# A change to a kernel

A Trainium2 kernel in raw Bass. Each change is traced through the code before it is run; then its result is given, and at the end why.

## The inputs

From the reference program:

~~~python
D_MODEL = 1024
BATCH = 1
SEQ = 512
DEPTH = 2
HEAD_DIM = 64
D_MIX = D_MODEL
HA = (D_MIX // 2) // (2 * HEAD_DIM)
HB = (D_MIX // 4) // HEAD_DIM
HC = (D_MIX // 4) // HEAD_DIM
WA = HA * 2 * HEAD_DIM
WB = HB * HEAD_DIM
WC = HC * HEAD_DIM
ROT_DIM = HEAD_DIM // 4
ROPE_THETA = 500000.0
Q_BLOCK = 128
LN_EPS = 1e-5
SUBLN_EPS = 1e-5
DEEPNORM_ALPHA = (2 * DEPTH) ** 0.25
DEEPNORM_BETA = (8 * DEPTH) ** -0.25
SPLIT_SIZES = (WA, WA, WA, WA, WB, WB, WB, HB, WB, WC, WC, WC, WC)
VALUE_SEGMENTS = (2, 6, 11)
D_IN = sum(SPLIT_SIZES)
SPLIT_POINTS = tuple(int(v) for v in np.cumsum(SPLIT_SIZES)[:-1])
DEPTH_2 = 1
A_HEADS = 4
A_HEAD_DIM = 128
IDX_HEADS = 8
IDX_DIM = 64
TOPK_MAX = 256
B_HEADS = 4
B_KEY_DIM = 128
B_VAL_DIM = 128
B_CHUNK = 64
C_HEADS = 4
C_Q_RANK = 384
C_KV_RANK = 256
C_NOPE = 128
C_ROPE = 64
C_V = 128
ROPE_THETA_2 = 10000.0
REL_BUCKETS = 32
REL_MAX_DIST = 128
D_FF = -(-8 * D_MODEL // (3 * 256)) * 256
QBLOCK = 128
EPS = 1e-6
N_BRANCH = 3
def setup_inputs(seed=0):
    out = dict(first_inputs(seed))
    for name, value in second_inputs(seed + 1).items():
        if name != "x":
            out[name + "_2"] = value
    return out
def setup_inputs(seed=0):
    import zlib
    import numpy as np
    out = dict(_drawn_inputs(seed))
    spreads = {}
    factors = {'b_forget': 51.825,
     'lambda_q1': 4.075,
     'lambda_q2': 3.062,
     'lambda_k2': 4.246,
     'subln_g': 8.0,
     'mla_q_norm_2': 8.0,
     'mla_kv_norm_2': 8.0,
     'hgrn_out_norm_2': 8.0,
     'attn_norm_2': 4.074,
     'ffn_norm_2': 5.291}
    for name, (base, spread) in spreads.items():
        noise = np.random.default_rng([zlib.crc32(name.encode()), seed]).standard_normal(out[name].shape)
        drawn = base * np.exp(spread * noise) if base else spread * noise
        out[name] = __import__('jax').numpy.asarray(drawn.astype(out[name].dtype))
    for name, factor in factors.items():
        out[name] = (out[name] * factor).astype(out[name].dtype)
    return out
~~~

## The kernel

This version passes the check below. Parts that the changes do not touch are left out, as marked.

~~~python
import math
from contextlib import ExitStack
import numpy as np
import concourse.bass as bass
from concourse import mybir
F32 = mybir.dt.float32
F32R = mybir.dt.float32r
BF16 = mybir.dt.bfloat16
I32 = mybir.dt.int32
U8 = mybir.dt.uint8
ACT = mybir.ActivationFunctionType
ALU = mybir.AluOpType
AX = mybir.AxisListType.X
P = 128
S = 512
NT = S // P
D = 1024
KD = D // P
DEPTH = 2
HD = 64
# ... lines 21 to 24 left out
PIECE = 4 * KD * P
# ... lines 26 to 30 left out
SHARED_AT, SHARED_END = 4 * SLOT, 4 * SLOT + 4 * KD * S
TAIL_RING = 9
RINGS_TAIL = [PIECE * i for i in range(TAIL_RING)], [PIECE * (TAIL_RING + i) for i in range(TAIL_RING)]
# ... lines 34 to 37 left out
LEVELS = 6
CHUNK = 64
DRAIN = 4
EXP_AND_LN = "natural_log_exp_and_others"
NCH = S // CHUNK
# ... lines 43 to 50 left out
(XQ, XK, XV, IQ, IK, IW, HQ, HF, HI, HG, MQ, MKV, MPE, GATE) = (
    0, 512, 640, 768, 1280, 1344, 1352, 1864, 2376, 2888, 3400, 3784, 4040, 4104)
# ... lines 53 to 89 left out
    for lv in range(LEVELS):
# ... lines 91 to 111 left out
N_GATES = 24
N_DOWN = KF // 2
EARLY = 8
IDX_SCALE = HD ** -0.5 * IDX_HEADS ** -0.5
# ... lines 116 to 122 left out
def split_two_pi():
    rest, parts = 2 * math.pi, []
    for bits in (8, 11):
        unit = 2.0 ** (math.floor(math.log2(rest)) - bits + 1)
# ... lines 127 to 137 left out
def plan(only_block1=False):
    steps, groups, slabs, pieces, items, units = [], [], [], [], [], []
    def slab(name, K=KD, cols=P, wide=False, split=True, **kw):
        n = 4 if wide else 1
        i = len(slabs)
        slabs.append(dict(name=name, K=K, cols=cols, wide=wide, split=split, last=None, first=None, pieces=[], each=K // n,
                          **kw))
        for q in range(n):
            at = {}
            for ring, on in zip(("raw", "high"), state["rings"]):
                if ring == "raw" or split:
                    at[ring] = on[state[ring] % len(on)]
                    state[ring] += 1
            slabs[i]["pieces"].append(len(pieces))
            elements = K * cols // n
            pieces.append(dict(slab=i, q=q, size=PIECE if "gate" in kw else 4 * elements, n=elements, split=split, after=state["after"],
                               raw=at["raw"], high=at.get("high")))
        return i
    def group(kind, slab=None, **kw):
        g = len(groups)
        groups.append(dict(kind=kind, slab=slab, g=g, **kw))
        if slab is not None:
            used(slab, g)
            if state["mid"] and kw.get("K") == KD:
                steps.append(("half", g))
                groups[g]["cut"] = 6 if kw.get("src") == "y" else KD // 2
                state["mid"]()
        if not kw.get("late"):
            steps.append(("group", g))
        return g
    def used(i, seq):
# ... lines 169 to 172 left out
    state = dict(lo=0, n=0, fin=0, rings=RINGS_1, raw=0, high=0, after=("ln_in", 1), bias=0, squared=None, mid=None,
                 rounds=[])
    def new_rings(rings):
        state["rings"], state["raw"], state["high"] = rings, 0, 0
    tables = [(h, t) for h in range(4) for t in range(-1, NT)]
    def rounds(n):
        for _ in range(min(n, len(state["rounds"]))):
            steps.append(("topk", state["rounds"].pop(0)))
    def tick():
        n = state["n"]
        for name, lag in stages:
            if state["lo"] <= n - lag < len(items):
                it = items[n - lag]
                if (it["kind"] == "I" and lag >= 2) or (name == "soft3" and it["kind"] != "C"):
                    continue
                steps.append((name, n - lag))
                if name == "soft2" and it["kind"] == "I" and it["head"] == IDX_HEADS - 1:
                    state["rounds"].extend((it["tile"], r) for r in range(TOPK // 8))
        rounds(2)
        if state["bias"] < len(tables) and n < len(items) and items[n]["kind"] == "I":
            h, t = tables[state["bias"]]
            if t < 0:
                state["shifted"] = group("bias_rows", head=h)
            else:
                steps.append(("bias_ends", group("bias", head=h, tile=t, rows=state["shifted"])))
            state["bias"] += 1
        if state["squared"] is not None:
            group("meansq", unit=state["squared"])
            steps.append(("fin2", state["squared"]))
            state["squared"] = None
        while state["fin"] < len(units) and units[state["fin"]]["last"] <= n - DRAIN:
            u = state["fin"]
            steps.append(("fin", u))
            if units[u]["kind"] == "A":
                state["squared"] = u
            state["fin"] += 1
        state["n"] += 1
    def flush():
# ... lines 211 to 213 left out
    def add_items(its):
        for it in its:
            it["n"] = len(items)
            items.append(it)
            if it.get("unit") is not None:
                units[it["unit"]]["last"] = it["n"]
    def weave(jobs, new_items):
        base = len(items)
        add_items(new_items)
        due = dict(done=0, credit=0.0, gain=0.0)
        def ticks(most):
            due["credit"] = min(due["credit"] + due["gain"], 3.0)
            while due["credit"] >= 1 and most and state["n"] < len(items) + DRAIN \
                    and (state["n"] >= len(items) or items[state["n"]]["after"] <= due["done"]):
                tick()
                due["credit"] -= 1
                most -= 1
        def between():
            if items[min(state["n"], len(items) - 1)]["kind"] in "BC" and state["squared"] is None:
                ticks(1)
        for fn, weight, needs in jobs:
            while state["n"] < base + needs:
                tick()
            due["gain"] = weight * RATES[items[min(state["n"], len(items) - 1)]["kind"]] / 2
            state["mid"] = between if items[min(state["n"], len(items) - 1)]["kind"] in "BC" else None
            if state["mid"] is None:
                due["credit"] += due["gain"]
            fn()
# ... lines 242 to 247 stand in the diff
    def wide_tiles(i, tiles, **kw):
        for t in tiles:
            group("T", i, N=512, K=KD, tile=t, **kw)
    values = {}
# ... lines 252 to 264 left out
    for l in range(DEPTH):
# ... lines 266 to 271 left out
        def rope_raw(h, i, l=l, raws=raws):
            raws[i] = group("F", slab("ak" if i else "aq", c0=128 * h, layer=l), K=KD, dst=("raw", i),
                            scale=HD ** -0.5 if i == 0 else 1.0, layer=l)
# ... lines 275 to 282 left out
        jobs = []
# ... lines 284 to 286 left out
        hold = {}
# ... lines 288 to 301 left out
        def bqk(c, i, l=l):
            group("F", slab("bqk", c0=256 * i + 128 * c, layer=l), K=KD, dst=("qk", 2 * c + i),
                  scale=HD ** -0.5 if i == 0 else 1.0, layer=l)
# ... lines 305 to 307 left out
        def cqk(c, i, l=l):
            group("F", slab("cqk", c0=256 * i + 128 * c, layer=l), K=KD, dst=("qk", 4 + 2 * c + i),
                  scale=HD ** -0.5 if i == 0 else 1.0, layer=l)
# ... lines 311 to 313 left out
        def gate(c, l=l):
            g = group("gate", slab("ag" if c < 4 else "bgcg", c0=128 * (c % 4), layer=l), K=KD, chunk=c, layer=l,
                      first=c >= 6)
# ... lines 317 to 321 left out
        its = []
# ... lines 323 to 327 left out
        for kind, base in (("B", 0), ("C", 2)):
            for c in range(2):
                units.append(dict(kind=kind, chunk=4 + base + c, layer=l))
                for e in range(2):
                    for t in range(NT):
                        its.append(dict(kind=kind, head=2 * c + e, tile=t, K=P * (t + 1), maps=1,
                                        unit=len(units) - 1, rows=(64 * e, 64),
# ... lines 335 to 352 left out
        wide_tiles(wo, (2, 3), dst=("resid", 0), src="y", layer=l)
# ... lines 354 to 375 left out
        else:
# ... lines 377 to 397 left out
            turn_rows(2, layer=l, norm=2)
            norm(3)
            mixer_values(1)
            sparse_values(2)
            turn_rows(3, layer=l, norm=3)
            mixer_values(2)
# ... lines 404 to 410 stand in the diff
def place_splits(steps, groups, slabs, pieces):
    def meets(a, b, size_a, size_b):
        return a is not None and b is not None and a < b + size_b and b < a + size_a
    for i, p in enumerate(pieces):
        for ring in ("raw", "high"):
            p["free_" + ring] = max((slabs[o["slab"]]["last"] for o in pieces[:i] if any(
# ... lines 417 to 419 left out
    for k, (op, arg) in enumerate(steps):
# ... lines 421 to 428 left out
    behind, before, n = {}, -1, 0
    for i, p in enumerate(pieces):
# ... lines 431 to 436 left out
        while steps[k + 1][0] not in ("group", "half", "down"):
            k += 1
        assert k < at[slabs[p["slab"]]["first"]]
        behind.setdefault(k, []).append(("split", i))
        before = k
    out = []
    for k, st in enumerate(steps):
# ... lines 444 to 450 stand in the diff
    for c in range(4):
        group("F", slab("iq", c0=128 * c), K=KD, dst=("qk", 4 + c), scale=1.0)
    steps.append(("sines", 0))
    group("F", slab("ik"), K=KD, dst=("ik", 0), scale=1.0)
    new_rings(RINGS_FRONT)
    hold, rot = {}, {}
# ... lines 457 to 464 left out
    jobs = [(lambda: from_rest("ak2", 0, ("ak", 0)), 1, 0)]
    for c in range(4):
        jobs.append((lambda c=c: from_rest("saq", c, ("qk", c)), 1, 0))
    for c in range(3):
        jobs.append((lambda c=c: latents_q(c), 1, 0))
    for c in range(2):
        jobs.append((lambda c=c: from_rest("mkv", c, ("ckv", c)), 1, 0))
    jobs.append((kpe, 1, 0))
    its = [dict(kind="I", head=h, tile=t, K=P * (t + 1), maps=1, unit=None, after=0)
           for t in range(NT - 1, 0, -1) for h in range(IDX_HEADS)]
# ... lines 475 to 481 stand in the diff
    hgrn_q(0)
    rounds(2)
    group("sumsq", what="cq", K=3)
    steps.append(("squares", "ckv"))
    steps.append(("latent", "cq"))
    hgrn_f(0)
# ... lines 488 to 506 left out
    rounds(len(state["rounds"]))
    s_kv = slab("kvb", K=2, cols=512, split=False, what=0)
    for h in range(4):
        group("F", s_kv, c0=128 * h, K=2, src="ckv", dst=("kn", h), scale=1.0)
        if h == 0:
            steps.extend([("hg_gate_d", (0, 1)), ("hg_diff", (0, 0))])
# ... lines 513 to 592 stand in the diff
            units.append(dict(kind=kind, chunk=h, layer=l))
# ... lines 594 to 612 stand in the diff
                steps.append(("split_x", ("mix", c - 1, 1)))
    steps.append(("split_x", ("mix", 7, 1)))
    for half in range(2):
        wo = slab("wo2", wide=True, cols=512, half=half)
        last = half == 1
        for t in range(NT + last):
# ... lines 619 to 631 left out
    assert max(k for k, st in enumerate(steps) if st[0] == "masked") < first_sparse
# ... lines 633 to 658 left out
    for op, arg in steps:
# ... lines 660 to 741 left out
                arg["groups"] = resid2[arg["tile"]]
# ... lines 743 to 762 left out
def two_blocks(nc, a, out, only_block1=False):
    pl = plan(only_block1)
    steps, groups, slabs, pieces, items, units = (
# ... lines 766 to 780 left out
    with ExitStack() as ctx:
# ... lines 782 to 788 left out
        W = sb("weights", [P, POOL_SLOTS * SLOT // 4])
        qk = sb("qk", [P, 8, S])
# ... lines 791 to 794 left out
        E = sb("E", [P, 2, 2, S])
# ... lines 796 to 854 left out
        keep = sb("chunk_keep", [P, S], BF16)
        akT, avv, ikT = X2[:, 0, :], X2[:, 1, :].rearrange("p (t n) -> p t n", t=NT), X2[:, 2, :]
        iw = col(NT * IDX_HEADS).rearrange("p (t h) -> p t h", h=IDX_HEADS)
        m8, ss, dec = col(8), col(2), col(NCH)
        mq_g, mkv_g, out_g, lbx, lbs = col(3), col(2), col(1), col(4), col(4)
        log_lb, l1p, oml, l1a = col(4), col(4), col(4), col(4)
        X = W[:, SHARED_AT // 4:SHARED_END // 4].rearrange("p (c n) -> p c n", n=S)
# ... lines 862 to 869 stand in the diff
        nz = [z[:, :], L[:, :, :].rearrange("p a n -> p (a n)")]
        final_3 = over("final_3", bias_at + 4 * KD * S, [P, D], F32)
        assert 4 * (KD * S + D) <= 4 * 4 * OFF[NT]
        final = nz + [hT[:, 6:8, :].rearrange("p a n -> p (a n)"), final_3[:, :]]
# ... lines 874 to 884 left out
        gate_e = sb("gate_logs", [P, S])
# ... lines 886 to 915 left out
        group_full = sem("group_full")
# ... lines 917 to 933 left out
        sig_ln, sig_min, sig_done = (
# ... lines 935 to 944 left out
        hg_act, hg_dve, hg_diff, hg_exp, hg_ready = (
# ... lines 946 to 949 left out
        mix_done, down_full, hg_ready0 = sem("mix_done"), sem("down_full"), sem("hgrn_cleared")
# ... lines 951 to 965 left out
        def passed_token(eng, wait_group, token):
            what, n = token
# ... lines 968 to 975 left out
        def columns(s_):
            name, c0 = s_["name"], s_.get("c0", 0)
# ... lines 978 to 1032 left out
        def consumed(eng, seq):
            if seq >= len(groups):
                eng.wait_ge(down_full, seq - len(groups) + 1)
            elif seq >= 0:
                eng.wait_ge(group_full, seq + 1)
        last_B = [max((n for n, it in enumerate(items) if it["kind"] == "B" and units[it["unit"]]["layer"] == l))
                  for l in range(DEPTH)]
        first_B = min(soft1_at[n] for n, it in enumerate(items) if it["kind"] == "B")
        last_C = max(n for n, it in enumerate(items) if it["kind"] == "C")
        last_M = max((n for n, it in enumerate(items) if it["kind"] == "M"), default=None)
# ... lines 1043 to 1049 stand in the diff
        n_gated = sum(gr["kind"] == "gate" and not gr["first"] for gr in groups)
# ... lines 1051 to 1056 stand in the diff
        hq_group = [gr["g"] for gr in groups if (gr.get("dst") or ("",))[0] == "hq"]
        puts = sorted(level_group.values())
        arg_prev_put = dict(zip(puts[1:], puts[:-1]))
        block = ctx.enter_context(nc.Block())
        @block.sync
        def _(sp):
# ... lines 1063 to 1090 left out
            for i, p in enumerate(pieces):
# ... lines 1092 to 1096 left out
                if p["after"][0] == "tail" and p["raw"] < SHARED_END and p["raw"] + p["size"] > SHARED_AT:
                    sp.wait_ge(group_full, last_hgrn + 1)
# ... lines 1099 to 1116 left out
        def _(pool):
# ... lines 1118 to 1165 left out
        def _(pe):
# ... lines 1167 to 1177 left out
            for op, arg in steps:
# ... lines 1179 to 1181 left out
                elif op in ("group", "half"):
                    gr = groups[arg]
                    g, kind = arg, gr["kind"]
                    ps, _ = bank_of(g)
                    if g >= PROJ_BANKS:
                        wait_group(g - PROJ_BANKS)
                    if gr["slab"] is not None:
# ... lines 1189 to 1204 left out
                        for k in range(begin, end):
# ... lines 1206 to 1208 left out
                            for j, (buf, ring, x_) in enumerate(terms):
                                w_ = weight_at(buf, gr["slab"], k, ring)
                                first, last = k == 0 and j == 0, k == K - 1 and j == len(terms) - 1
# ... lines 1212 to 1215 left out
                                else:
                                    c0 = gr.get("c0", 0)
                                    mm = nc.tensor.matmul(ps[:, :], w_[:, c0:c0 + P], x_[:, k, :],
                                                          start=first, stop=last)
                        if op == "group":
                            mm.then_inc(group_full, 1)
                    elif kind == "swap":
                        wait_group(gr["raw"])
                        nc.tensor.matmul(ps[:, :], cn(f"swap{gr['table'] + 1}"), raw[:, gr["ring"], :],
                                         start=True, stop=True).then_inc(group_full, 1)
                    elif kind == "spread_cum":
                        pe.wait_ge(cum_done, gr["nth"])
                        h = gr["head"]
                        nc.tensor.matmul(ps[:, :], cn("ident")[0:4, h:h + 1].to_broadcast([4, P]), cum,
                                         start=True, stop=True).then_inc(group_full, 1)
                    elif kind == "bias_table":
                        nc.tensor.matmul(ps[0:4, 0:2 * P], table_in[0:REL_BUCKETS, :], z[0:REL_BUCKETS, 2 * P + S:STAGED_Z],
                                         start=True, stop=True).then_inc(group_full, 1)
                    elif kind == "bias_rows":
                        pe.wait_ge(bias_ready, 1)
                        pe.wait_ge(table_loaded, 16)
                        nc.tensor.matmul(ps[:, :], circulant[:, gr["head"], :], onehot_back,
                                         start=True, stop=True).then_inc(group_full, 1)
                    elif kind == "bias":
                        wait_group(gr["rows"])
                        t = gr["tile"]
                        nc.tensor.matmul(ps[:, 0:P * (t + 1)], shifted[:, t * P:(t + 1) * P], onehot[:, 0:P * (t + 1)],
                                         start=True, stop=True).then_inc(group_full, 1)
                    elif kind == "turn_cum":
# ... lines 1245 to 1247 left out
                        mm.then_inc(group_full, 1)
                    elif kind in ("meansq", "hg_meansq"):
                        if kind == "meansq":
                            pe.wait_ge(sq_done, gr["nth"])
                        else:
                            pe.wait_ge(hg_sq, gr["head"] + 1)
                        nc.tensor.matmul(ps[:, :], cn("ones"), tg[:, 1, :],
                                         start=True, stop=True).then_inc(group_full, 1)
                    elif kind == "sumsq":
                        pe.wait_ge(lat_sq, 1 if gr["what"] == "cq" else 2)
# ... lines 1258 to 1260 left out
                        mm.then_inc(group_full, 1)
                    elif kind == "to_hT":
# ... lines 1263 to 1271 left out
                            mm = nc.tensor.transpose(ps[:, j * P:(j + 1) * P], row[:, k * P:(k + 1) * P], cn("ident"))
                        mm.then_inc(group_full, 1)
                    elif kind == "hg_attn":
                        h, lv = gr["head"], gr["level"]
# ... lines 1276 to 1282 stand in the diff
                        for i in range(NT):
                            r = slice(i * P, (i + 1) * P)
                            mm = nc.tensor.matmul(ps[:, r], kk[:, r], qq[:, r], start=True, stop=True)
                        mm.then_inc(group_full, 1)
                    elif kind == "hg_turn":
                        pe.wait_ge(hg_kd, gr["head"] + 1)
# ... lines 1289 to 1291 left out
                        mm.then_inc(group_full, 1)
                    elif kind == "hg_state":
                        wait_group(turn_group[gr["head"]])
# ... lines 1295 to 1302 left out
                        mm.then_inc(group_full, 1)
                    elif kind == "hg_out":
# ... lines 1305 to 1314 left out
                        mm.then_inc(group_full, 1)
# ... lines 1316 to 1355 left out
                            mm = nc.tensor.matmul(ps[:, 0:K], qk[:, it["head"], tq], akT[:, 0:K], start=True, stop=True)
# ... lines 1357 to 1371 left out
                    u, t, i = it["unit"], it["tile"], turned_at[arg] - 1
# ... lines 1373 to 1406 left out
        def _(act):
# ... lines 1408 to 1410 left out
            def link(ins):
                act.wait_ge(act_step, step.on(ins))
            def log1p_exp_abs(dst, src, **kw):
                link(nc.scalar.activation(dst, src, ACT.Abs, **kw))
                link(nc.scalar.activation(dst, dst, ACT.Exp, scale=-1.0))
                return nc.scalar.activation(dst, dst, ACT.Ln, bias=1.0)
            def root(dst, src, n, which):
                link(nc.scalar.activation(dst, src, ACT.Ln, scale=1.0 / n, bias=eps[:, which:which + 1]))
                return nc.scalar.activation(dst, dst, ACT.Exp, scale=-0.5)
            nc.scalar.preload_act_table_set(EXP_AND_LN)
# ... lines 1421 to 1427 stand in the diff
                    act.wait_ge(prep, N_PREP)
                elif op == "group":
                    gr = groups[arg]
                    g, kind = arg, gr["kind"]
# ... lines 1432 to 1436 left out
                    act.wait_ge(group_full, g + 1)
# ... lines 1438 to 1440 left out
                    elif kind == "T" and dst[0] == "av":
                        nc.scalar.activation(avv[:, gr["tile"], :], ps[:, 0:P], ACT.Copy)
                        nc.scalar.activation(iw[:, gr["tile"], :], ps[:, P:P + IDX_HEADS], ACT.Copy,
                                             scale=IDX_SCALE).then_inc(read, 1)
                    elif kind == "F" and dst[0] == "raw":
                        if gr["raw_free"]:
                            act.wait_ge(rot_done, gr["raw_free"])
                        nc.scalar.activation(raw[:, dst[1], :], ps[:, :], ACT.Copy, scale=gr["scale"]).then_inc(read, 1)
# ... lines 1449 to 1455 left out
                    elif kind == "F" and dst[0] == "cumlog":
                        if gr["nth"] > 1:
                            act.wait_ge(cum_done, gr["nth"] - 1)
                        log1p_exp_abs(cum_l, ps[0:4, :], bias=bfc[0:4, gr["layer"]:gr["layer"] + 1]).then_inc(cum_ln, 1)
# ... lines 1460 to 1464 left out
                        nc.scalar.activation(b_at(gr["head"], gr["tile"]), ps[:, 0:P * (gr["tile"] + 1)], ACT.Copy)\
                            .then_inc(read, 1)
                    elif kind == "spread_cum":
                        nc.scalar.activation(ckb[:, gr["head"], :], ps[:, :], ACT.Copy).then_inc(read, 1)
# ... lines 1469 to 1475 left out
                    elif kind == "gate":
# ... lines 1477 to 1480 left out
                        log1p_exp_abs(tg[:, 0, :], ps[:, :]).then_inc(gate_ln, 1)
                        n_gate += 1
                    elif kind == "ffgate":
# ... lines 1484 to 1488 left out
                        log1p_exp_abs(e, ps[:, :]).then_inc(gate_ln, 1)
                        n_gate += 1
                        act.wait_ge(gate_min, gr["min_nth"])
                        nc.scalar.activation(e, e, ACT.Exp).then_inc(gate_sig, 1)
# ... lines 1493 to 1500 left out
                    elif kind == "hg_turn":
                        nc.scalar.activation(hF, ps[:, :], ACT.Copy).then_inc(read, 1)
# ... lines 1503 to 1563 left out
                elif op == "fin":
                    u = units[arg]
                    act.wait_ge(pv_done, turned_at[u["last"]])
# ... lines 1567 to 1570 left out
                    elif u["kind"] != "C":
                        dst = oc if u["kind"] == "M" else y
                        nc.scalar.activation(dst[:, u["chunk"], :], O[arg % 2][:, :], ACT.Copy).then_inc(o_free["other"], 1)
                elif op == "fin2":
                    g = units[arg]["meansq"]
                    act.wait_ge(group_full, g + 1)
                    root(tg[:, 1, :], bank_of(g)[0][:, :], P, 0).then_inc(bank_of(g)[1], 1)
                elif op in ("ln_in", "ln"):
# ... lines 1579 to 1581 left out
                    nc.scalar.activation(lnv[:, 1:2], lnv[:, 0:1], ACT.Exp, scale=-0.5).then_inc(rstd_done, 1)
                elif op == "layer":
                    act.wait_ge(lam_dot, 2 * (arg + 1))
                    nc.scalar.activation(lam_s[:, 2:4], lam_s[:, 0:2], ACT.Exp).then_inc(lam_exp, 1)
                elif op == "bounds":
                    act.wait_ge(lb_d, 1)
                    nc.scalar.activation(lbs, lbs, ACT.Exp).then_inc(lb_a, 1)
                    act.wait_ge(lb_d, 2)
                    nc.scalar.activation(l1p, lbx, ACT.Ln, scale=-1.0, bias=1.0)
                    nc.scalar.activation(log_lb, lbs, ACT.Ln, scale=LOG_SCALE).then_inc(lb_a, 1)
# ... lines 1592 to 1597 left out
                elif op == "norm":
# ... lines 1599 to 1604 left out
                    if k >= 2:
                        act.wait_ge(group_full, arg["turned"])
# ... lines 1607 to 1622 left out
                elif op == "latent":
# ... lines 1624 to 1626 left out
                    act.wait_ge(group_full, g + 1)
                    root(tg[:, 1, :], bank_of(g)[0][:, :], 384 if arg == "cq" else 256, 1).then_inc(bank_of(g)[1], 1)
                elif op == "hg_gate_a":
                    h, part = arg
                    if part == 0:
# ... lines 1632 to 1640 stand in the diff
                    if lv < LEVELS:
                        nc.scalar.activation(hG[:, 0:256], hG[:, 0:256], ACT.Exp)
                        nc.scalar.activation(hG[:, 256:512], hG[:, 256:512], ACT.Exp, scale=-1.0).then_inc(hg_exp, 1)
                    else:
# ... lines 1645 to 1650 stand in the diff
                    nc.scalar.activation(hQD, hB, ACT.Exp).then_inc(hg_de, 1)
                elif op == "hg_norm":
                    g = head_meansq[arg]
                    act.wait_ge(group_full, g + 1)
                    root(tg[:, 1, :], bank_of(g)[0][:, :], P, 1).then_inc(bank_of(g)[1], 1)
                elif op == "tail":
                    act.wait_ge(group_full, tail_group)
# ... lines 1658 to 1669 left out
                elif op == "split_x":
# ... lines 1671 to 1678 left out
                    elif name == "act":
                        wait_group(ffup_group[k0])
                        if k0 >= EARLY:
                            act.wait_ge(group_full, ffup_group[-1] + 1)
# ... lines 1683 to 1692 left out
        def _(dve):
# ... lines 1694 to 1696 left out
            def link(ins):
                dve.wait_ge(dve_step, step.on(ins))
# ... lines 1699 to 1702 left out
            def layernorm(src, t, nth, rows_need):
# ... lines 1704 to 1714 left out
                nc.vector.scalar_tensor_tensor(h_tok[:, t, :], h_tok[:, t, :], lnv[:, 1:2], rows[:, 1, :],
                                               ALU.mult, ALU.add).then_inc(ln_done, 1)
            for op, arg in steps:
# ... lines 1718 to 1784 left out
                        nc.vector.tensor_tensor(acts[gr["chunk"]], ps[:, :], tg[:, gr["ring"], :], ALU.mult).then_inc(read, 1)
# ... lines 1786 to 1821 left out
                    nc.vector.tensor_tensor(y[:, u["chunk"], :], O[arg % 2][:, :], y[:, u["chunk"], :], ALU.mult)\
# ... lines 1823 to 1825 left out
                    h, t = gr["head"], gr["tile"]
# ... lines 1827 to 1891 left out
                        if it["head"] == 0 and it["tile"] == 1:
# ... lines 1893 to 1911 left out
                        dve.wait_ge(soft2_done, max(n for n, it in enumerate(items) if it["kind"] == "I" and it["tile"] == t) + 1)
# ... lines 1913 to 1931 left out
                    nc.vector.scalar_tensor_tensor(y[:, u["chunk"], :], O[arg % 2][:, :], gcol, tg[:, 1, :],
                                                   ALU.mult, ALU.mult).then_inc(o_free["A"], 1)
# ... lines 1934 to 1945 left out
                elif op == "prep":
# ... lines 1947 to 1950 left out
                    nc.vector.tensor_copy(keep[:, :], z[:, 2 * P:2 * P + S]).then_inc(prep, 1)
# ... lines 1952 to 2021 left out
                        ins = nc.vector.scalar_tensor_tensor(x[:, k, :], x[:, k, :], gg[:, k:k + 1], tg[:, 1, :],
                                                             ALU.mult, ALU.mult)
                    ins.then_inc(lat_done, 1)
                elif op == "hg_gate_d" and arg[1] == 0:
                    h = arg[0]
                    if h == 0:
                        for b_ in (hQD, hATT, z[:, :]):
                            nc.vector.memset(b_, 0.0).then_inc(hg_ready0, 1)
                        dve.wait_ge(hg_ready0, 3)
# ... lines 2031 to 2050 stand in the diff
                        ref = halves(hB, 0, hb)[:, :, hb - 1:hb].to_broadcast([P, S // (2 * hb), hb])
                        nc.vector.tensor_tensor(gu, halves(hB, 1, hb), ref, ALU.subtract)
                        nc.vector.tensor_tensor(gl, halves(hB, 0, hb), ref, ALU.subtract).then_inc(hg_diff, 1)
                    else:
                        b8 = hB.rearrange("p (n c) -> p n c", c=CHUNK)
                        last = b8[:, :, CHUNK - 1:CHUNK].to_broadcast([P, NCH, CHUNK])
                        nc.vector.tensor_tensor(hG.rearrange("p (n c) -> p n c", c=CHUNK), last, b8, ALU.subtract)\
                            .then_inc(hg_diff, 1)
                elif op == "hg_level":
# ... lines 2060 to 2067 stand in the diff
                        .then_inc(hg_ready, 1)
                    dve.wait_ge(hg_ready, LEVELS * h + lv + 1)
                elif op == "hg_put":
                    gr = groups[arg]
                    ps, read = bank_of(arg)
                    dve.wait_ge(group_full, arg + 1)
                    mk = masks8[:, (gr["level"] + 1) * P:(gr["level"] + 2) * P]
                    if arg_prev_put.get(arg) is not None:
                        wait_group(arg_prev_put[arg])
                    nc.vector.copy_predicated(hATT.rearrange("p (i t) -> p i t", i=NT),
                                              mk[:, None, :].to_broadcast([P, NT, P]),
# ... lines 2079 to 2084 stand in the diff
                    nc.vector.tensor_tensor(hA, hK, hG, ALU.mult).then_inc(hg_kd, 1)
                elif op == "hg_chain":
                    h, gs = arg
                    for g in gs:
                        dve.wait_ge(group_full, g + 1)
                    for n in range(NCH - 1):
# ... lines 2091 to 2097 left out
                        if n >= NCH - 3:
                            ins.then_inc(read, 1)
                            dve.wait_ge(read, use(gs[n % 2]))
# ... lines 2101 to 2107 left out
                elif op == "split_x":
# ... lines 2109 to 2111 left out
                    if name == "act":
                        nc.vector.tensor_tensor(acts_low[k0], acts[k0], acts_high[k0], ALU.subtract).then_inc(x_low, 1)
                        continue
                    nc.vector.tensor_tensor(xl[name][:, k0:k0 + n, :], whole[name][:, k0:k0 + n, :],
                                            xh[name][:, k0:k0 + n, :], ALU.subtract).then_inc(x_low, 1)
# ... lines 2117 to 2126 left out
def kernel(**inputs):
# ... lines 2128 to 2131 left out
    given = dict(inputs, constants=constants())
# ... lines 2133 to 2139 left out
~~~

## The check

Each version is built for the chip and then run in the instruction-level simulator with its race detector on. The run must end, and the outputs must be finite and agree with the reference within bounds. A version can fail by a data race, a semaphore race, a deadlock, NaN or inf, wrong values, a read of memory that it has not written, or a refusal by the build. The simulator fills memory that was never written with NaN and refuses most reads of bytes that still belong to an earlier tile.

## Change 1, to the kernel above

~~~diff
--- before.py
+++ after.py
@@ -242,6 +242,13 @@
             state["mid"] = None
             due["done"] += 1
             ticks(3)
+    def paced(jobs, new_items):
+        add_items(new_items)
+        for fn, ticks in jobs:
+            fn()
+            for _ in range(ticks):
+                if state["n"] < len(items) + DRAIN:
+                    tick()
     def turn_rows(t, **kw):
         for half in range(2):
             group("to_hT", tile=t, half=half, **kw)
@@ -404,7 +411,7 @@
             sparse_values(3)
             mixer_values(3)
     if not only_block1:
-        second(steps, groups, slabs, items, units, state, slab, used, group, turn_rows, wide_tiles, weave, flush, new_rings, rounds)
+        second(steps, groups, slabs, items, units, state, slab, used, group, turn_rows, wide_tiles, weave, paced, flush, new_rings, rounds)
     place_splits(steps, groups, slabs, pieces)
     y_ready = annotate(steps, groups, items, units)
     return dict(y_ready=y_ready, steps=steps, groups=groups, slabs=slabs, pieces=pieces, items=items, units=units)
@@ -444,7 +451,7 @@
         out.append(st)
         out.extend(behind.get(k, []))
     steps[:] = out
-def second(steps, groups, slabs, items, units, state, slab, used, group, turn_rows, wide_tiles, weave, flush, new_rings, rounds):
+def second(steps, groups, slabs, items, units, state, slab, used, group, turn_rows, wide_tiles, weave, paced, flush, new_rings, rounds):
     l = DEPTH
     steps.append(("bounds", 0))
     steps.append(("angles", 0))
@@ -475,7 +482,7 @@
     weave(jobs, its)
     flush()
     def hgrn_q(h):
-        group("F", slab("hgrn", c0=HQ + 128 * h), K=KD, dst=("hq", 0), scale=P ** -0.5)
+        group("F", slab("hgrn", c0=HQ + 128 * h), K=KD, dst=("hq", h), scale=P ** -0.5)
     def hgrn_f(h):
         group("F", slab("hgrn", c0=HF + 128 * h), K=KD, dst=("hf", 0), scale=1.0)
     steps.append(("squares", "cq"))
@@ -513,80 +520,59 @@
     s_kv = slab("kvb", K=2, cols=512, split=False, what=128)
     for t in range(NT):
         group("T", s_kv, N=512, K=2, tile=t, src="ckv", dst=("V", 0))
-    jobs = []
     def put_back():
         if hold.get("put") is not None:
             steps.append(("hg_put", hold["put"]))
         hold["put"] = None
     def hgrn_level(h, lv):
+        put_back()
         if lv + 1 < LEVELS:
             steps.append(("hg_level", (h, lv + 1)))
             steps.append(("hg_diff", (h, lv + 2)))
         else:
             steps.append(("hg_decay", h))
-        g = group("hg_attn", head=h, level=lv)
+        hold["put"] = group("hg_attn", head=h, level=lv)
+    def hgrn_turn(h):
         put_back()
-        hold["put"] = g
+        group("hg_turn", head=h)
+        if h < 3:
+            steps.append(("hg_diff", (h + 1, 0)))
     def hgrn_state(h):
-        group("hg_turn", head=h)
-        put_back()
-        if h < 3:
-            hgrn_q(h + 1)
-        gs = [group("hg_state", head=h, part=i) for i in range(2)]
-        if h < 3:
-            hgrn_f(h + 1)
-        steps.append(("hg_chain", (h, gs)))
-        hold["states"] = gs
-        if h < 3:
-            steps.append(("hg_gate_a", (h + 1, 0)))
-        hold["g"] = hgrn_gate(h)
-        if h < 3:
-            steps.append(("hg_gate_d", (h + 1, 0)))
+        hold["states"] = [group("hg_state", head=h, part=i) for i in range(2)]
+        steps.append(("hg_chain", (h, hold["states"])))
     def hgrn_out(h):
-        hold["hgout"] = group("hg_out", head=h, states=hold["states"])
-        if h < 3:
-            steps.append(("hg_gate_a", (h + 1, 1)))
+        group("hg_out", head=h, states=hold["states"])
+    def hgrn_meansq(h):
         group("hg_meansq", head=h)
+    def hgrn_norm(h):
         steps.append(("hg_norm", h))
         steps.append(("gate3", hold["g"]))
-        if h < 3:
-            steps.append(("hg_gate_d", (h + 1, 1)))
-            steps.append(("hg_diff", (h + 1, 0)))
     def hgrn_gate(h):
-        g = group("gate", slab("hgrn", c0=HG + 128 * h), K=KD, chunk=4 + h, layer=l, first=False, unit=None)
-        steps.append(("gate2", g))
-        return g
-    for h in range(4):
-        for lv in range(-1, LEVELS):
-            jobs.append((lambda h=h, lv=lv: hgrn_level(h, lv), 1, 0))
-            if h == 0 and 2 <= lv < 2 + NT:
-                jobs.append((lambda t=lv - 2: steps.append(("masked", t)), 0, 0))
-        jobs.append((lambda h=h: hgrn_state(h), 3, 0))
-        jobs.append((lambda h=h: hgrn_out(h), 2, 0))
-    def gate_ready(i):
-        if 0 <= i < N_GATES:
-            steps.append(("sig_min", i))
-    def gate_logs(i):
-        if 0 <= i < N_GATES:
-            steps.append(("sig_ln", i))
-    def gate_out(i):
-        if 0 <= i < N_GATES:
-            steps.append(("sig_out", i))
+        put_back()
+        hold["g"] = group("gate", slab("hgrn", c0=HG + 128 * h), K=KD, chunk=4 + h, layer=l, first=False, unit=None)
+    def gate_step(h, *what):
+        if h < 4:
+            steps.extend((name, (h, part)) for name, part in what)
+    def next_f(h):
+        if h < 4:
+            put_back()
+            hgrn_f(h)
+    def next_q(h):
+        if h < 4:
+            put_back()
+            hgrn_q(h)
+            gate_step(h, ("hg_gate_a", 0))
+    given = [0]
     def tail_gate(i):
-        gate_ready(i - 2)
-        gate_logs(i - 1)
-        gate_out(i - 2)
+        for what, n in (("sig_min", i - 2), ("sig_ln", i - 1), ("sig_out", i - 2)):
+            if 0 <= n < N_GATES:
+                steps.append((what, n))
         if i < N_GATES:
             put_back()
             group("sigmoid", slab("gate2", at=1024 * TAIL_ORDER[i // 8] + 128 * (i % 8)), K=KD, nth=i)
-    mixed, given = [], 0
-    for j, job in enumerate(jobs):
-        mixed.append(job)
-        while given < N_GATES and given * len(jobs) <= j * N_GATES:
-            mixed.append((lambda i=given: tail_gate(i), 1, 0))
-            given += 1
-    assert given == N_GATES
-    jobs = mixed
+    def next_gate():
+        tail_gate(given[0])
+        given[0] += 1
     its = []
     for kind in "MX":
         for h in range(4):
@@ -594,19 +580,55 @@
             for t in range(NT):
                 its.append(dict(kind=kind, head=h, tile=t, K=P * (t + 1), maps=1, unit=len(units) - 1,
                                 rows=(0, P), q=h, k=None, v=(128 * h if kind == "M" else 0, 128), after=0))
-    weave(jobs, its)
-    for i in (N_GATES, N_GATES + 1):
-        tail_gate(i)
+    jobs = []
+    for h in range(4):
+        last = h == 3
+        def level(lv, ticks, h=h):
+            jobs.append((lambda: hgrn_level(h, lv), ticks))
+            if h == 1 and 0 <= lv < NT:
+                jobs.append((lambda: steps.append(("masked", lv)), 0))
+        level(-1, 1)
+        jobs.append((lambda h=h: next_f(h + 1), 0))
+        level(0, 1)
+        jobs.append((lambda h=h: next_q(h + 1), 0))
+        level(1, 0)
+        jobs.append((next_gate, 0))
+        jobs.append((lambda h=h: gate_step(h + 1, ("hg_gate_d", 0)), 0))
+        level(2, 1)
+        jobs.append((lambda h=h: gate_step(h + 1, ("hg_gate_a", 1)), 0))
+        level(3, 0)
+        jobs.append((next_gate, 1))
+        jobs.append((lambda h=h: gate_step(h + 1, ("hg_gate_d", 1)), 0))
+        level(4, 0)
+        jobs.append((lambda h=h: hgrn_gate(h), 1))
+        level(5, 1)
+        jobs.append((lambda: steps.append(("gate2", hold["g"])), 0))
+        jobs.append((next_gate, 0))
+        jobs.append((lambda h=h: hgrn_turn(h), 1))
+        jobs.append((lambda h=h: hgrn_state(h), 1))
+        jobs.append((next_gate, int(last)))
+        jobs.append((lambda h=h: hgrn_out(h), int(last)))
+        if not last:
+            jobs.append((next_gate, 0))
+        jobs.append((lambda h=h: hgrn_meansq(h), int(last)))
+        if not last:
+            jobs.append((next_gate, 0))
+        jobs.append((lambda h=h: hgrn_norm(h), 0))
+    paced(jobs, its)
     flush()
-    new_rings(RINGS_TAIL)
     state["after"] = ("tail", 0)
     steps.append(("tail", 0))
+    steps.append(("split_x", ("ya", 0, 4)))
+    while given[0] < N_GATES:
+        next_gate()
+    new_rings(RINGS_TAIL)
     branches = [("ya", "yb", "oc")[b] for b in TAIL_ORDER]
-    steps.append(("split_x", (branches[0], 0, 4)))
     for b, src in enumerate(branches):
         for c in range(8):
             group("up", slab("up2", K=4, at=128 * c, what="w_up_%s_2" % "abc"[TAIL_ORDER[b]], gate=8 * b + c), K=4, src=src,
                   branch=b, chunk=c, ring=c % 2)
+            if b == 0 and c in (0, 2):
+                next_gate()
             if c == 1 and b < 2:
                 steps.append(("split_x", (branches[b + 1], 0, 4)))
             if b == 2 and c:
@@ -862,8 +884,9 @@
         cqT, ckvT, qp, kpe = PR, PT, X[:, 5:7, :], X[:, 7, :]
         flat = h_tok[:, :, :].rearrange("p t (a n) -> p (t a) n", n=S)
         qn, kn = flat[:, 0:4, :], flat[:, 4:8, :]
-        hF, hA, hK, hQ = (qk[:, 4 + i, :] for i in range(4))
-        hB, hG, hQD, hKE, hATT = (X[:, i, :] for i in range(5))
+        hF, hA = qk[:, 4, :], qk[:, 5, :]
+        hB0, hG, hQD, hKE, hATT = (X[:, i, :] for i in range(5))
+        by_head = [(hB0, qk[:, 6, :], qk[:, 7, :]), (E[:, 0, 1, :], E[:, 1, 1, :], ikT)]
         hQT, hKT = [hQD, z[:, 0:S]], [hKE, z[:, S:2 * S]]
         states = raw[:, :, :].rearrange("p a (b v) -> p (a b) v", v=P)
         mix = V[:, :, :].rearrange("p t (a n) -> p (t a) n", n=S)
@@ -1043,7 +1066,7 @@
         last_up = max((gr["g"] for gr in groups if gr["kind"] == "up"), default=None)
         n_ln = NT * (DEPTH + 1)
         ffup_group = [gr["g"] for gr in groups if gr["kind"] == "ffup"]
-        tail_group = next((gr["g"] for gr in groups if gr["kind"] == "up"), None)
+        tail_group = None if only_block1 else next(arg for op, arg in steps[steps.index(("tail", 0)):] if op == "group")
         n_swaps = sum(gr["kind"] == "swap" for gr in groups)
         sig_group = [gr["g"] for gr in groups if gr["kind"] == "sigmoid"]
         last_hgrn = max((gr["g"] for gr in groups if gr["kind"] == "hg_out"), default=None)
@@ -1051,6 +1074,7 @@
         table_group = next((gr["g"] for gr in groups if gr["kind"] == "bias_table"), None)
         arg_group = {gr["what"]: gr["g"] for gr in groups if gr["kind"] == "sumsq"}
         level_group = {(gr["head"], gr["level"]): gr["g"] for gr in groups if gr["kind"] == "hg_attn"}
+        out_group = {gr["head"]: gr["g"] for gr in groups if gr["kind"] == "hg_out"}
         turn_group = {gr["head"]: gr["g"] for gr in groups if gr["kind"] == "hg_turn"}
         head_meansq = {gr["head"]: gr["g"] for gr in groups if gr["kind"] == "hg_meansq"}
         hf_group = [gr["g"] for gr in groups if (gr.get("dst") or ("",))[0] == "hf"]
@@ -1276,7 +1300,7 @@
                         if lv < 0:
                             pe.wait_ge(hg_dve, 2 * (h + 1))
                             wait_group(gr["slots"]["hq"][1])
-                            kk, qq = hK, hQ
+                            _, kk, qq = by_head[h % 2]
                         else:
                             pe.wait_ge(hg_ready, LEVELS * h + lv + 1)
                             kk, qq = hKT[lv % 2], hQT[lv % 2]
@@ -1421,7 +1445,7 @@
             act.wait_ge(eps_set, 4)
             plain = {"qk": lambda d: qk[:, d, :], "ik": lambda d: ikT, "ak": lambda d: akT,
                      "cq": lambda d: cqT[:, d, :], "ckv": lambda d: ckvT[:, d, :], "qn": lambda d: qn[:, d, :],
-                     "kn": lambda d: kn[:, d, :], "hf": lambda d: hF, "hq": lambda d: hQ}
+                     "kn": lambda d: kn[:, d, :], "hf": lambda d: hF, "hq": lambda d: by_head[d % 2][2]}
             for op, arg in steps:
                 if op == "prep":
                     act.wait_ge(consts_in, N_CONSTS_IN)
@@ -1632,9 +1656,10 @@
                         wait_group(hf_group[h])
                         log1p_exp_abs(hA, hF).then_inc(hg_act, 1)
                     else:
+                        _, hK, _ = by_head[h % 2]
                         act.wait_ge(hg_dve, 2 * h + 1)
-                        nc.scalar.activation(hG, hB, ACT.Exp)
-                        log1p_exp_abs(hKE, hA).then_inc(hg_act, 1)
+                        nc.scalar.activation(hK, hK, ACT.Exp)
+                        log1p_exp_abs(hF, hA).then_inc(hg_act, 1)
                 elif op == "hg_diff":
                     h, lv = arg
                     act.wait_ge(hg_diff, (LEVELS + 1) * h + lv + 1)
@@ -1645,6 +1670,7 @@
                         nc.scalar.activation(hG, hG, ACT.Exp).then_inc(hg_exp, 1)
                 elif op == "hg_decay":
                     h = arg
+                    hB, _, _ = by_head[h % 2]
                     b8 = hB.rearrange("p (n c) -> p n c", c=CHUNK)
                     act.wait_ge(group_full, level_group[(h, LEVELS - 2)] + 1)
                     nc.scalar.activation(dec, b8[:, :, CHUNK - 1], ACT.Exp)
@@ -2031,20 +2057,23 @@
                     wait_group(hf_group[h])
                     wait_group(hq_group[h])
                     dve.wait_ge(hg_act, 2 * h + 1)
-                    link(nc.vector.scalar_tensor_tensor(hK, hF, 0.0, hA, ALU.min, ALU.subtract))
-                    nc.vector.tensor_tensor(hB, hK, hF, ALU.subtract)
-                    nc.vector.tensor_scalar(hA, hK, l1a[:, h:h + 1], None, ALU.add).then_inc(hg_dve, 1)
+                    hB, hK, _ = by_head[h % 2]
+                    link(nc.vector.scalar_tensor_tensor(hB, hF, 0.0, hA, ALU.min, ALU.subtract))
+                    nc.vector.tensor_tensor(hK, hB, hF, ALU.subtract)
+                    nc.vector.tensor_scalar(hA, hB, l1a[:, h:h + 1], None, ALU.add).then_inc(hg_dve, 1)
                     dve.wait_ge(hg_dve, 2 * h + 1)
                 elif op == "hg_gate_d":
                     h = arg[0]
                     dve.wait_ge(hg_act, 2 * h + 2)
-                    link(nc.vector.tensor_scalar(hK, hK, l1p[:, h:h + 1], log_lb[:, h:h + 1], ALU.add, ALU.max))
-                    link(nc.vector.tensor_tensor(hKE, hKE, hK, ALU.add))
-                    link(nc.vector.tensor_tensor_scan(hB, keep[:, :], hKE, 0.0, ALU.mult, ALU.add))
-                    nc.vector.tensor_scalar(hK, hG, oml[:, h:h + 1], None, ALU.mult).then_inc(hg_dve, 1)
+                    hB, hK, _ = by_head[h % 2]
+                    link(nc.vector.tensor_scalar(hB, hB, l1p[:, h:h + 1], log_lb[:, h:h + 1], ALU.add, ALU.max))
+                    link(nc.vector.tensor_tensor(hF, hF, hB, ALU.add))
+                    link(nc.vector.tensor_tensor_scan(hB, keep[:, :], hF, 0.0, ALU.mult, ALU.add))
+                    nc.vector.tensor_scalar(hK, hK, oml[:, h:h + 1], None, ALU.mult).then_inc(hg_dve, 1)
                     dve.wait_ge(hg_dve, 2 * (h + 1))
                 elif op == "hg_diff":
                     h, lv = arg
+                    hB, _, _ = by_head[h % 2]
                     if lv < LEVELS:
                         hb = 1 << lv
                         gu, gl = (hG[:, 256 * i:256 * i + 256].rearrange("p (n b) -> p n b", b=hb) for i in range(2))
@@ -2060,8 +2089,11 @@
                     h, lv = arg
                     hb = 1 << lv
                     gu, gl = (hG[:, 256 * i:256 * i + 256].rearrange("p (n b) -> p n b", b=hb) for i in range(2))
+                    _, hK, hQ = by_head[h % 2]
                     if lv >= 2:
                         dve.wait_ge(group_full, level_group[(h, lv - 2)] + 1)
+                    if lv == 0 and h:
+                        dve.wait_ge(group_full, out_group[h - 1] + 1)
                     dve.wait_ge(hg_exp, (LEVELS + 1) * h + lv + 1)
                     nc.vector.tensor_tensor(halves(hQT[lv % 2], 1, hb), halves(hQ, 1, hb), gu, ALU.mult)
                     nc.vector.tensor_tensor(halves(hKT[lv % 2], 0, hb), halves(hK, 0, hb), gl, ALU.mult)\
@@ -2079,6 +2111,7 @@
                                               ps[:, :].rearrange("p (i t) -> p i t", i=NT)).then_inc(read, 1)
                 elif op == "hg_decay":
                     h = arg
+                    _, hK, hQ = by_head[h % 2]
                     dve.wait_ge(hg_exp, (LEVELS + 1) * (h + 1))
                     dve.wait_ge(hg_de, h + 1)
                     nc.vector.tensor_tensor(hQD, hQD, hQ, ALU.mult)
~~~

### Trace

1. Hunks in order.
- `paced`: runs each job, then a fixed count of ticks. Signature and call gain `paced`.
- `hgrn_q`: dst becomes `("hq", h)`.
- HGRN jobs: gate steps of head h+1 move up among head h's levels. `put_back` now precedes the group after each attention group. `masked` moves to head 1. Gates go through `next_gate`.
- Tail: `tail` and the first `split_x` come before the leftover sigmoid groups, and `new_rings(RINGS_TAIL)` after them.
- Views: `by_head` gives (hB, hK, hQ) as (X0, qk6, qk7) or (E[:,0,1], E[:,1,1], ikT).
- `tail_group`: first group after `tail`. `out_group` is new.
- PE, ACT and DVE use `by_head`. The gate scratch is now hK and hF instead of hG and hKE.
- `hg_level` gains a wait on `out_group[h-1]`.

2. Ticks. One head has level -1:1, 0:1, 2:1, gate after level 3:1, `hgrn_gate`:1, level 5:1, turn:1, state:1, which is 8. Head 3 adds 3 (`int(last)` three times). The total is 3*8+11 = 35, against 32 items + DRAIN 4 = 36. `flush` follows. The first X item is number 16, so its first stage cannot come before tick 16. `masked` for tiles 0..3 is emitted in head 1 between ticks 9 and 12. The assertion on `first_sparse` holds.

3. Closures. `level` binds h by default and lv by argument, and its `masked` lambda reads that lv. `hold["g"]` is read when the `gate2` job runs, after `hgrn_gate(h)`. `given` is a list. No late binding goes wrong.

4. Gates. Heads 0..2 issue 6 each and head 3 issues 4, so 22. The while loop adds numbers 22 and 23. The calls at b=0, c=0 and c=2 have i=24 and 25: `sig_min` 22, `sig_ln` 23, `sig_out` 22, then `sig_min` 23, `sig_out` 23. All 24 complete. Gates 22 and 23 belong to branch b=2, c=6 and 7, far behind those two calls.

5. Is `tail_group` circular? ACT does `act.wait_ge(group_full, tail_group)`, meaning groups 0..tail_group-1. The new value is the first group after the step, sigmoid 22. The old expression (first `up`) would have made ACT wait for sigmoids 22 and 23 before it could evacuate them; the new one does not. The step search looks for "group" only; `paced` leaves `state["mid"]` at the None set by `weave`, so no "half" comes first.

6. Diff order. `hgrn_level(h,-1)` emits level 0 and diff 1, and level 4 emits level 5 and diff 6. Diff (h+1,0) comes in `hgrn_turn(h)`. Each head has seven diffs, so `(LEVELS + 1) * h + lv + 1` still counts correctly. `hg_ready` still has six per head. Diff (h+1,0) overwrites hG after `hg_decay(h)` read it on DVE, and the tick between the two has `link` waits on DVE. The last ACT write of hG was awaited by `hg_exp`.

7. Gate arithmetic. DVE forms hB = min(hF,0)-hA, hK = hB-hF, hA = hB+l1a. ACT waits `hg_dve` 2h+1, exponentiates hK in place and writes hF from hA. DVE then adds and maximises hB, sums into hF, scans into hB, and scales hK by `oml`. This is the old formula with hK and hB exchanged and hG/hKE replaced. Each dependent DVE op has a `link` or a cross-engine wait; hK comes from ACT and is covered by `hg_act` 2h+2.

8. hF life. Head 1's projection lands in hF during head 0, after attention level -1 of head 0, for which PE waited `hg_dve` 2. ACT waits that later group's `group_full`, so the head 0 scan has read hF. `hg_turn(h)` overwrites hF: PE waited `hg_kd` h+1, posted by DVE after gate_d(h+1,1). The next `next_f` group follows both state matmuls in PE order, and the Trainium skill's TensorE page states that MATMULs complete in program order. Closed.

9. hA life. gate_a(h+1,0) and gate_d(h+1,0) write it, and ACT reads it before `hg_act` 2h+4. DVE waits for that in gate_d(h+1,1), emitted after level 3. `hg_decay(h)`, emitted at level 5, writes hA afterwards. PE turns it, and ACT evacuates the turn before the next gate_a. Ordered.

10. Two-head views. Head h+1 reuses head h-1's buffers. hQ is rewritten by ACT after a group later than turn(h-1), which needed `hg_kd` h, posted after the `hQD*hQ` multiply. hB was last read by ACT for `hg_de`, on which DVE waited. hK as a PE operand was finished before the level puts. Order closes. The lists `hf_group` and `hq_group` go in head order, and at level -1 of head h the latest hq is head h's.

11. Are E[:,0,1], E[:,1,1] and ikT free? M and X items have maps=1, and the indexer items were flushed before `hgrn_q(0)`. The lines that index E are left out; its [P,2,2,S] shape fits ring by map, with the second map unused here. No printed line conflicts.

12. hQD, hKE, hATT. `hg_level(h,0)` overwrites hQD, which hg_out(h-1) reads; the new wait on `out_group[h - 1]` orders it, and that group is earlier, so no cycle forms. hATT's put at level -1 waits for an attention group later than hg_out(h-1).

13. Does PE read part of hKE never written? The old gate wrote all of hKE; now level 0 writes only `halves(hKT[0], 0, 1)`, while PE reads `kk[:, r]` whole, and the memset loop covers hQD, hATT and z, not hKE. hKE is X[:,3], inside the `weights` tensor at SHARED_AT. Whether block 1's ring filled those bytes is in left-out lines. The name and the tail rings' overlap test suggest a region shared with weight pieces, leaving stale finite weights. Wrong rows are dropped by `copy_predicated`, so values survive; a never-written region would fail the check. This stays open as a risk, not shown.

14. Banks. Between gate and `gate2` there is only attention level 5; `gate2` precedes the next group. In heads 0..2 hg_out now has a sigmoid before meansq and another before `hg_norm`/`gate3`. If hg_out's bank were released only by gate3 with PROJ_BANKS at 2, PE would stall at meansq. The evacuation lines and the constant are left out. Every attention put now precedes the next group, which needs fewer banks than before.

15. The early `split_x` of ya runs while sigmoids 22 and 23 still read their operand. The split buffers' places are left out; printed lines show no alias. Gate slabs keep the earlier rings until `new_rings`.

16. Weighing. No printed line yields a certain fault. The riskiest new accesses are the lower-half-only hKE, closed for values by the predicated copy, and the early overwrite of hQD, closed by the `out_group` wait. Remaining doubt ranks hKE's first contents, then hg_out's bank, then hidden aliases of E. The forecast is a pass.

Verdict before the run: it passes the check (chance of passing: 66 in 100).

### Result

The version read memory that it had not written, or went out of bounds.

~~~text
RuntimeError: Attempt to read data for sbuf tensor weights (id: 6) accessed memory that's potentially conflicting with
  - weights_rounded_49 (line 824, 
~~~

## Trying a fix

Step 13 found it: `weights` is the tensor of `hKE`, and `weights_rounded_49` likely an old weight piece on its unwritten half. The message is cut after `line 824`. One full write of `hKE` before level 0 of head 0 is needed, where `hg_act` already orders it.

~~~diff
--- before.py
+++ after.py
@@ -2066,4 +2066,6 @@
                     h = arg[0]
                     dve.wait_ge(hg_act, 2 * h + 2)
+                    if h == 0:
+                        link(nc.vector.memset(hKE, 0.0))
                     hB, hK, _ = by_head[h % 2]
                     link(nc.vector.tensor_scalar(hB, hB, l1p[:, h:h + 1], log_lb[:, h:h + 1], ALU.add, ALU.max))
~~~

The zeros give all of `hKE` to `weights` before `hg_level` writes its half, and PE waits for `hg_ready` after both. The write comes no earlier than the old ACT write and leaves `hg_ready0` at three. The added `dve_step` increment is likely counted by `link` itself. What remains is a fault that this early stop hid: the bank of `hg_out`, the halves of `E`, or the early `split_x`. Chance of passing: 76 in 100.

The patched version passed the check.

The run confirms that zeroing `hKE` in `hg_gate_d` removes the refused read; it was not run on a chip. This removes what the check refuses and keeps all of change 1, for one more DVE memset and `link`. It likely changes no result on a chip, since it only replaces stale values in rows that the mask drops; so it satisfies the check rather than mends wrong numbers. "One full write of `hKE`" asks too much: the half that level 0 leaves would do. The piece's origin and the counting of `dve_step` were guesses at left-out lines. The memset loop in `hg_gate_d` part 0 may be another place; its wait for three on `hg_ready0` would then have to count four.

## Why change 1 failed

The check's text decides the case: the simulator "refuses most reads of bytes that still belong to an earlier tile". Before the change, `log1p_exp_abs(hKE, hA)` and `tensor_tensor(hKE, hKE, hK, ALU.add)` wrote all of `hKE` for head 0. Change 1 moved both to `hF`, so `hg_level` (0, 0) made the first write, 256 of 512 columns.

On a chip the numbers would likely stand (not run). Column s of `kk` reaches only output row s, and `copy_predicated` picks under a mask. The old code left gate logs in those columns and passed.

The trace in hindsight. Step 13 reached the place, then asked the wrong question. It assumed that stale weights would be acceptable because wrong rows are masked, and treated only never-written bytes as dangerous. Step 16 repeated this with "closed for values by the predicated copy".

The check text lists both cases as failures. Either history of the bytes, never written or left by weight pieces, fails the check, so the choice between the two did not need settling. Only a write of those bytes through `weights` in left-out lines could have saved the read. The printed `X = W[:, SHARED_AT // 4:SHARED_END // 4]`, the removed writes to `hKE`, and the memset loop covering `hQD`, `hATT` and `z` were enough to forecast a failure as likely.

The open doubts of steps 11, 14 and 15, over `E`, the `hg_out` bank and the early `split_x`, concern code that the patched version leaves unchanged, and it passes. The counts of 35 ticks and 22 gates recount correctly.

To carry over. When scratch work moves out of a buffer that aliases older storage, check whether that scratch write was the only full write before a partly filled operand is read whole. A later mask on the result does not excuse the read under this checker.
